# A change to a kernel

A Trainium2 kernel in raw Bass. Each change is traced through the code before it is run; then its result is given, and at the end why.

## The inputs

From the reference program:

~~~python
D_MODEL = 1024
BATCH = 1
SEQ = 256
DEPTH = 2
GRID_W = 64
NA_HEADS = 8
NA_HEAD_DIM = 64
NA_WIDTH = NA_HEADS * NA_HEAD_DIM
NA_KR_MAX = 8
NA_KW = 16
HY_WIDTH = 512
HY_SHORT = 3
HY_POS_BANDS = 16
HY_POS_DIM = 1 + 2 * HY_POS_BANDS
HY_FFN_HIDDEN = 64
HY_DECAY_TARGET = 1e-2
HY_FAST_PCT = 0.3
HY_SLOW_PCT = 1.5
HY_FILTER_SCALE = 0.03
N_BRANCHES = 2
IN_WIDTH = 3 * NA_WIDTH + 3 * HY_WIDTH + N_BRANCHES * D_MODEL
PEER_HEADS = 8
PEER_NKEYS = 128
PEER_N = PEER_NKEYS * PEER_NKEYS
PEER_DKEY = 256
PEER_TOPK = 16
PEER_CHUNK = 128
EPS = 1e-6
kernel_name = "hybrid_na_hyena_peer_encoder"
_drawn_inputs = setup_inputs
def setup_inputs(seed: int = 0) -> dict:
    key = jax.random.key(seed)
    ks = iter(jax.random.split(key, 32))
    def nrm(shape, scale):
        return jax.random.normal(next(ks), shape, jnp.float32) * scale
    return {
        "x": nrm((BATCH, SEQ, D_MODEL), 1.0),
        "norm1_g": 1.0 + nrm((DEPTH, D_MODEL), 0.02),
        "w_in": nrm((DEPTH, D_MODEL, IN_WIDTH), D_MODEL ** -0.5),
        "gate_b": nrm((DEPTH, N_BRANCHES, D_MODEL), 0.02),
        "na_q_g": 1.0 + nrm((DEPTH, NA_HEAD_DIM), 0.02),
        "na_k_g": 1.0 + nrm((DEPTH, NA_HEAD_DIM), 0.02),
        "na_rpb": nrm((DEPTH, NA_HEADS, 2 * NA_KR_MAX - 1, 2 * NA_KW - 1), 0.02),
        "hy_conv_w": nrm((DEPTH, HY_SHORT, 3 * HY_WIDTH), HY_SHORT ** -0.5),
        "hy_conv_b": nrm((DEPTH, 3 * HY_WIDTH), 0.02),
        "hy_w1": nrm((DEPTH, HY_POS_DIM, HY_FFN_HIDDEN), HY_POS_DIM ** -0.5),
        "hy_b1": nrm((DEPTH, HY_FFN_HIDDEN), 0.02),
        "hy_freq": 1.0 + nrm((DEPTH, HY_FFN_HIDDEN), 0.02),
        "hy_w2": nrm((DEPTH, HY_FFN_HIDDEN, HY_FFN_HIDDEN), HY_FFN_HIDDEN ** -0.5),
        "hy_b2": nrm((DEPTH, HY_FFN_HIDDEN), 0.02),
        "hy_w3": nrm((DEPTH, HY_FFN_HIDDEN, 2 * HY_WIDTH), HY_FILTER_SCALE * HY_FFN_HIDDEN ** -0.5),
        "hy_bias": nrm((DEPTH, HY_WIDTH), 1.0),
        "w_up_na": nrm((DEPTH, NA_WIDTH, D_MODEL), NA_WIDTH ** -0.5),
        "w_up_hy": nrm((DEPTH, HY_WIDTH, D_MODEL), HY_WIDTH ** -0.5),
        "w_out": nrm((DEPTH, D_MODEL, D_MODEL), D_MODEL ** -0.5),
        "norm2_g": 1.0 + nrm((DEPTH, D_MODEL), 0.02),
        "peer_wq": nrm((DEPTH, D_MODEL, PEER_HEADS * PEER_DKEY), D_MODEL ** -0.5),
        "peer_subkeys": nrm((DEPTH, PEER_HEADS, 2, PEER_NKEYS, PEER_DKEY // 2), (PEER_DKEY // 2) ** -0.5),
        "peer_u": nrm((DEPTH, PEER_N, D_MODEL), D_MODEL ** -0.5),
        "peer_v": nrm((DEPTH, PEER_N, D_MODEL), D_MODEL ** -0.5),
    }
def setup_inputs(seed=0):
    import zlib
    import numpy as np
    out = dict(_drawn_inputs(seed))
    spreads = {}
    factors = {'gate_b': 8.0,
     'na_q_g': 8.0,
     'na_k_g': 8.0,
     'na_rpb': 8.0,
     'hy_b1': 8.0,
     'hy_freq': 8.0,
     'hy_b2': 8.0,
     'norm2_g': 8.0,
     'peer_wq': 2.918,
     'peer_subkeys': 2.918,
     'peer_u': 3.248,
     'peer_v': 2.905}
    for name, (base, spread) in spreads.items():
        noise = np.random.default_rng([zlib.crc32(name.encode()), seed]).standard_normal(out[name].shape)
        drawn = base * np.exp(spread * noise) if base else spread * noise
        out[name] = __import__('jax').numpy.asarray(drawn.astype(out[name].dtype))
    for name, factor in factors.items():
        out[name] = (out[name] * factor).astype(out[name].dtype)
    return out
~~~

## The kernel

This version passes the check below. Parts that the changes do not touch are left out, as marked.

~~~python
import math
from contextlib import ExitStack
import numpy as np
import concourse.bass as bass
from concourse import mybir
from concourse.alu_op_type import AluOpType as ALU
P = 128
D = 1024
S = 256
DEPTH = 2
GRID_W = 64
ROWS = S // GRID_W
# ... lines 13 to 21 left out
NK = 128
# ... lines 23 to 26 left out
RING = 4
HT = D // 2
T_QK, T_V, T_HY, T_GATE = 0, 8, 12, 24
T_UP, T_OUT, T_WQ, T_U = 40, 48, 56, 72
T_VT = T_U + NK
TILES = T_VT + NK
GROUPS = TILES // RING
HEAD = 2
EDGE = 2
SORTED = 52
ROUTED = 60
# ... lines 38 to 41 left out
TOK = 4
PAIRS = TOK // 2
TGROUPS = S // TOK
LATE = NK - ROUTED
C_G1, C_G2, C_GB, C_QG, C_KG, C_CW, C_CB = 0, 8, 16, 32, 33, 34, 70
N_COLS = 82
QUAD = P // 4
WARM = 17
F32 = mybir.dt.float32
BF16 = mybir.dt.bfloat16
FP16 = mybir.dt.float16
F32R = mybir.dt.float32r
# ... lines 54 to 60 stand in the diff
ROUTE_BANKS = (2, 3, 5, 7)
WEIGHT_SCALE = 2.0 ** 15
TABLE_SCALE = 2.0 ** 12
EXPERT_SCALE = 2.0 ** 8
ROW_SCALE = 2.0 ** 6
PRODUCT_SCALE = ROW_SCALE * TABLE_SCALE
MAGIC = 1.5 * 2.0 ** 23
# ... lines 68 to 73 stand in the diff
    def at(self, layer, count):
        return layer * self.per_layer + count
def encoder_kernel(nc, x_in, stream, subkeys, cols, ffn_cols, w1_in, w2_in, w3_in, skip_in, rpb_in,
                   pos_in, dft_in, decay_in, spread_in, mask_in, mats_in, iota_in, out):
    ctx = ExitStack()
    with ctx:
        def sb(name, shape, dt=F32):
            return ctx.enter_context(nc.sbuf_tensor(name, shape, dt))
        def sem(name):
            return ctx.enter_context(nc.semaphore(name))
        def sig(name, per_layer):
            return Signal(sem(name), per_layer)
        arena_at = (nc.sbuf_base + 31) // 32 * 32
        arena = sb("arena", [P, NK * S])
        ring = sb("ring", [P, RING, D])
# ... lines 89 to 207 left out
        head_loaded = [sem(f"head_loaded{tile}") for tile in range(HEAD)]
        head_hi = [sem(f"head_hi{tile}") for tile in range(HEAD)]
        head_lo = [sem(f"head_lo{tile}") for tile in range(HEAD)]
# ... lines 211 to 213 left out
        x_loaded = [sem(f"x_loaded{b}") for b in range(KT // 2)]
        net_in = sig("net_in", 16 * 4)
        taps_in = sig("taps_in", 16 * 4)
        tables_in = sig("tables_in", 16 * (1 + ROWS))
        table_in = sig("table_in", 16)
        dft_hi_ready = sig("dft_hi_ready", 1)
        dft_lo_ready = sig("dft_lo_ready", 1)
        filters_hi_ready = sig("filters_hi_ready", 4)
        filters_lo_ready = sig("filters_lo_ready", 4)
        z_hi_ready = sig("z_hi_ready", TT)
        z_lo_ready = sig("z_lo_ready", TT)
# ... lines 225 to 232 stand in the diff
        x_summed = sig("x_summed", KT // 2)
        x_kept = sig("x_kept", KT // 2)
        gate_bias_ready = sem("gate_bias_ready")
        raw_hi_ready = sig("raw_hi_ready", 2 * KT)
        raw_ready = sig("raw_ready", 2 * KT)
        sq_ready = sig("sq_ready", KT // 2 + KT)
        sq_used = sig("sq_used", KT // 2 + KT - 1)
        sum_ready = sig("sum_ready", 2)
        ms_done = sig("ms_done", 2)
        root_ready = sig("root_ready", 2)
        h_made = sig("h_made", KT)
# ... lines 244 to 296 left out
        onehot_j_made = sig("onehot_j_made", TGROUPS)
        onehot_ready = sig("onehot_ready", TGROUPS)
        g_done = sig("g_done", TGROUPS)
        g_used = sig("g_used", TGROUPS)
        late_stored = sig("late_stored", LATE)
        v_sum = sig("v_sum", 1)
        early_sum = sig("early_sum", 1)
        sum_by_act = sig("sum_by_act", 3)
        sum_by_dve = sig("sum_by_dve", 1)
        delta_done = sig("delta_done", 4)
        early_turned = sig("early_turned", 0)
        act_chain = sem("act_chain")
# ... lines 309 to 322 stand in the diff
                    sp.dma_start(dst, src).then_inc(signal.sem, 16)
                def offsets(r):
                    qt, p0 = r // 2, (r % 2) * GRID_W
                    small(tables_in, bias[p0:p0 + GRID_W, qt, :, :].rearrange("c h s -> c (h s)"),
                          rpb_in[at, r, :, :, :, :].rearrange("a c h k n -> (a c) (h k n)"))
                if l:
                    sp.wait_ge(x_summed.sem, x_summed.at(l - 1, 1))
                small(net_in, w1[0:POS, :], w1_in[at].rearrange("a p n -> (a p) n"))
                small(net_in, pos[0:POS, :, :], pos_in)
                small(net_in, ffn_col[:, 0:3], ffn_cols[at].rearrange("a p n -> (a p) n"))
                small(net_in, w2, w2_in[at].rearrange("a p n -> (a p) n"))
                def taps(slot):
                    if slot == 0:
                        small(taps_in, spread, spread_in)
                    elif slot == 1:
                        small(taps_in, w3, w3_in[at].rearrange("a p b n -> (a p) b n"))
                    elif slot == 3:
# ... lines 340 to 361 stand in the diff
            def load_half(tile, half):
                columns = slice(half * HT, (half + 1) * HT)
                sp.dma_start(ring[:, tile, columns], stream[tile:tile + 1, :, columns].rearrange("a p n -> (a p) n")
                             ).then_inc((head_loaded[tile], ring_full[tile].sem)[half], 16)
            load_half(0, 0)
            load_x(0)
            load_half(1, 0)
            load_x(1)
            load_x(2)
            load_half(0, 1)
            load_x(3)
            load_half(1, 1)
            sp.dma_start(iota[:, :], iota_in).then_inc(iota_in_sbuf, 16)
            sp.dma_start(mats[:, :, :], mats_in).then_inc(mats_loaded, 16)
            load(2, 2)
            load(3, 3)
            for l in range(DEPTH):
# ... lines 379 to 385 stand in the diff
                sp.dma_start(out[:, two, tokens], xT[:, two, tokens]).then_inc(stored, 16)
            store(1, 0, slice(0, S))
            store(2, 1, slice(0, S))
            for tt in range(TT):
                for b in (2, 3):
                    store(1 + 2 * tt + b, b, slice(tt * P, (tt + 1) * P))
# ... lines 392 to 409 stand in the diff
                        "p a t -> p (a t)"), e_hi[:, n % RING, :], ALU.subtract).then_inc(e_lo_ready.sem, 1)
                with pool.Fori(0, NK // RING) as i:
                    for s in range(RING):
                        expert_low(i, s)
            for l in range(DEPTH):
                pool_layer(l)
        @block.scalar
        def _(act):
            steps = [0]
            def high_wait(l, i, tile):
                slot = ring_full[tile % RING]
                act.wait_ge(slot.sem, slot.at(l, i * 16 + 16 * (tile // RING + 1)))
                if tile >= RING:
                    act.wait_ge(tile_done.sem, tile_done.at(l, i * RING + (tile + 1 - RING)))
                elif l:
                    act.wait_ge(tile_done.sem, tile_done.at(l - 1, TILES + tile + 1 - RING))
            def high_part(l, i, tile):
                high_wait(l, i, tile)
                slot = tile % RING
                nc.scalar.activation(w_hi[:, slot, :], ring[:, slot, :], ACT.Copy, scale=TABLE_SCALE
# ... lines 430 to 437 stand in the diff
                    act.wait_ge(ring_full[tile].sem, 16)
                else:
                    act.wait_ge(head_loaded[tile], 16)
                nc.scalar.activation(w_hi[:, tile, columns], ring[:, tile, columns], ACT.Copy, scale=TABLE_SCALE
                                     ).then_inc(hi_ready.sem if half else head_hi[tile], 1)
            act.dma_start(cols_sb[:, :, :], cols).then_inc(cols_in, 16)
            def act_layer(l):
                n_split = [0]
                col = cols_sb[:, l, :]
                def split_next():
                    n = n_split[0]
                    n_split[0] += 1
                    high_part(l, 0, n)
                    scale_tile(n)
# ... lines 452 to 464 left out
                def copy_tile(tile, m, dst):
                    tile_wait(tile)
                    nc.scalar.activation(dst, bank[m % 4][:, 0:S], ACT.Copy, scale=1.0 / PRODUCT_SCALE
                                         ).then_inc(tile_copied.sem, 1)
                    split_behind(tile)
                def raw_high(n, k, src):
                    gain = (C_G1, C_G2)[n - 1]
                    nc.scalar.activation(raw_hi[n][:, k, :], src, ACT.Copy,
                                         scale=col[:, gain + k:gain + k + 1]).then_inc(raw_hi_ready.sem, 1)
# ... lines 474 to 498 left out
                    act.wait_ge(ms_done.sem, ms_done.at(l, n))
                    if n == 1:
                        nc.scalar.activation(v_rms[:, 0, :], v_ms_ps, ACT.Sqrt, bias=eps_col[:, :])
                    root(norm_tmp, ms_ps, P, root_ready.sem)
                def norm_high(n, pairs):
                    for b in pairs:
                        act.wait_ge(h_made.sem, h_made.at(l, (n - 1) * (KT // 2) + b + 1))
                        nc.scalar.activation(act_hi[:, 2 * b:2 * b + 2, :].rearrange("p a t -> p (a t)"),
                                             h_ps[b % 2][:, :], ACT.Copy).then_inc(h_hi_ready.sem, 1)
                if l:
                    sum_copy(l - 1, 0, 0)
# ... lines 510 to 520 stand in the diff
                else:
                    act.wait_ge(eps_set, 1)
                    load_table(ACT.Copy)
                    head_high(0, 0)
                    act.wait_ge(gains_ready, 1)
                    raw_high_pair(0)
                    head_high(1, 0)
                    raw_high_pair(1)
                    raw_high_pair(2)
                    head_high(0, 1)
                    raw_high_pair(3)
# ... lines 532 to 543 stand in the diff
                for m in range(8):
                    tile_wait(T_QK + m)
                    if m == 2:
                        norm_root(1)
                    nc.scalar.activation(qk_raw[:, m, :], bank[m % 4][:, 0:S], ACT.Copy, scale=1.0 / PRODUCT_SCALE)
                    nc.scalar.activation(qk_sq[:, m, :], bank[m % 4][:, 0:S], ACT.Square, scale=1.0 / PRODUCT_SCALE
                                         ).then_inc(tile_copied.sem, 1)
                    split_behind(T_QK + m)
                    if 4 <= m <= 6:
                        norm_high(1, ((0,), (1, 2), (3,))[m - 4])
                def hyena_in(n):
                    copy_tile(T_HY + n, 8 + n, u_pad[:, n, 1:S + 1])
# ... lines 556 to 566 left out
                for tt in range(TT):
                    nc.scalar.activation(v_tok[:, tt, :], bank[6 + tt][:, :], ACT.Copy,
                                         scale=v_rms[:, 2, tt:tt + 1]).then_inc(v_ready.sem, 1)
                sine(2, h2)
                act.wait_ge(table_in.sem, table_in.at(l, table_in.per_layer))
                nc.scalar.activation(dft_hi, dft[:, 0:2, :, :], ACT.Copy).then_inc(dft_hi_ready.sem, 1)
                for n in range(4):
                    hyena_in(n)
                for n in range(4):
                    act.wait_ge(filters_ready.sem, filters_ready.at(l, n + 1))
                    nc.scalar.activation(filters_hi[:, n, :], filters[:, n // TT, n % TT, :], ACT.Copy
# ... lines 578 to 580 left out
                for ri in range(2):
                    act.wait_ge(spec_done.sem, spec_done.at(l, 2 * ri + 1))
                    nc.scalar.activation(even_part[:, ri, :], bank[4 + 2 * ri][:, :], ACT.Copy
# ... lines 584 to 586 left out
                def gate(m):
                    tile_wait(T_GATE + m)
                    nc.scalar.activation(gates[:, m, :], bank[m % 4][:, 0:S], ACT.Tanh, scale=0.5 / PRODUCT_SCALE,
# ... lines 590 to 600 left out
                def keep_even(ri):
                    act.wait_ge(zf_done.sem, zf_done.at(l, 2 * ri + 1))
                    nc.scalar.activation(z_even[:, ri, :], bank[4 + 2 * ri][:, :], ACT.Copy
# ... lines 604 to 611 left out
                for h in range(NH):
                    gate(2 * h)
                    act.wait_ge(pT_done.sem, pT_done.at(l, h + 1))
                    nc.scalar.activation(probs_T[:, h % 2, :, :], bank[6][:, :].rearrange(
                        "p (k q) -> p k q", k=TT), ACT.Copy).then_inc(pT_ready.sem, 1)
# ... lines 617 to 623 left out
                    if h == NH - 2:
                        for tt in range(TT):
                            act.wait_ge(zt_done.sem, zt_done.at(l, tt + 1))
                            nc.scalar.activation(z_hi[:, tt, :], bank[4 + tt][:, :], ACT.Copy
                                                 ).then_inc(z_hi_ready.sem, 1)
                keep_even(1)
                def merged_high(m):
                    act.wait_ge(merged_sum.sem, merged_sum.at(l, m + 1))
                    dst = act_hi[:, m, :] if m < 4 else merged_hi[:, m - 4, :]
                    nc.scalar.activation(dst, bank[m % 4][:, S:2 * S], ACT.Copy, scale=1.0 / TABLE_SCALE
                                         ).then_inc(merged_hi_ready.sem, 1)
                def mixed_high(ct):
                    act.wait_ge(mixed_made.sem, mixed_made.at(l, ct + 1))
                    nc.scalar.activation(act_hi[:, 4 + ct, :].rearrange("p (t e) -> p e t", e=TT),
                                         bank[4 + ct][:, 0:S].rearrange("p (e t) -> p e t", e=TT), ACT.Copy,
                                         scale=ROW_SCALE).then_inc(mixed_hi_ready.sem, 1)
# ... lines 640 to 649 left out
                split_behind(T_OUT - 1)
                for m in range(8):
                    act.wait_ge(out_sum.sem, out_sum.at(l, m + 1))
                    raw_high(2, m, bank[4 + m % 4][:, 0:S])
                    square_one(m)
                    split_behind(T_OUT + m)
                act.dma_start(subk[:, :, :], subkeys[l:l + 1].rearrange("a p m n -> (a p) m n")
                              ).then_inc(subk_in.sem, 16)
                load_table(ACT.Sqrt)
                norm_root(2)
                for s in range(RING):
                    split_behind(T_WQ + s)
# ... lines 662 to 671 stand in the diff
                    nc.scalar.activation(s_all[:, tt, g * 512:(g + 1) * 512], bank[4 + g][:, :], ACT.Copy,
                                         scale=1.0 / PRODUCT_SCALE).then_inc(score_copied.sem, 1)
                def gelu(i, n, to=None):
                    act.wait_ge(tile_done.sem, tile_done.at(l, i * RING + (T_U + n + 1)))
                    dst = experts[:, bass.ds(i * RING + n, 1), :].rearrange("p a t -> p (a t)")
                    nc.scalar.activation(dst, bank[n % 4][:, 0:S], ACT.Gelu_apprx_tanh, scale=1.0 / PRODUCT_SCALE
                                         ).then_inc(gelu_done.sem, 1)
                def gelus(first, count):
                    with act.Fori(0, count // RING) as i:
                        for s in range(RING):
                            gelu(i, first + s)
                            high_part(l, i, T_U + first + s + RING)
                            scale_tile(T_U + first + s + RING)
                def expert_high(i, n):
                    nc.scalar.activation(e_hi[:, n % RING, :], experts[:, bass.ds(i * RING + n, 1), :].rearrange(
                        "p a t -> p (a t)"), ACT.Copy).then_inc(e_hi_ready.sem, 1)
                def late_gelu(i, n, to=fresh):
                    act.wait_ge(tile_done.sem, tile_done.at(l, i * RING + (T_U + ROUTED + n + 1)))
                    stored_before = n if to is fresh else n - 1
                    if stored_before > 0:
                        act.wait_ge(late_stored.sem, late_stored.at(l, i * RING + stored_before))
                    nc.scalar.activation(to[n % 2], bank[n % 2][:, 0:S], ACT.Gelu_apprx_tanh,
                                         scale=1.0 / PRODUCT_SCALE).then_inc(gelu_done.sem, 1)
                    high_part(l, i, T_U + ROUTED + n + RING)
                    scale_tile(T_U + ROUTED + n + RING)
                load_table(ACT.Gelu_apprx_tanh)
                gelus(0, SORTED - RING)
                load_table(ACT.Exp)
                act.wait_ge(best_ready.sem, best_ready.at(l, 1))
                nc.scalar.activation(expd[:, :, :], expd[:, :, :], ACT.Exp).then_inc(expd_ready.sem, 1)
                load_table(ACT.Gelu_apprx_tanh, 1)
                gelus(SORTED - RING, ROUTED + RING - SORTED)
# ... lines 704 to 712 stand in the diff
                        for first in range(RING):
                            expert_high(0, first)
                    late_gelu(0, n, last_fresh)
                def v_parts(i, n):
                    act.wait_ge(tile_done.sem, tile_done.at(l, i * RING + (T_VT + n + 1)))
                    expert_high(i, n + RING)
                    high_part(l, i, T_VT + n + RING)
                for n in range(RING):
                    if n == 1:
                        act.wait_ge(late_stored.sem, late_stored.at(l, LATE))
                    v_parts(0, n)
                with act.Fori(0, NK // RING - 2) as i:
                    for s in range(RING):
                        v_parts(i, RING + s)
                if l + 1 < DEPTH:
                    for tile in range(HEAD):
                        high_part(l + 1, 0, tile)
            def sum_copy(l, half, tt):
                if half and l == DEPTH - 1:
                    act.wait_ge(early_sum.sem, early_sum.at(l, 1))
                elif half:
                    act.wait_ge(tile_done.sem, tile_done.at(l, TILES))
                else:
                    act.wait_ge(v_sum.sem, v_sum.at(l, 1))
                nc.scalar.activation(v_out[:, 2 * half + tt, :], bank[4 + 2 * half + tt][:, :], ACT.Copy,
                                     scale=1.0 / (EXPERT_SCALE * TABLE_SCALE)).then_inc(sum_by_act.sem, 1)
# ... lines 739 to 742 left out
            act.wait_ge(tile_done.sem, tile_done.at(DEPTH - 1, TILES))
            for j in range(2):
                nc.scalar.activation(v_out[:, 3, j * S:(j + 1) * S], bank[7][:, j * S:(j + 1) * S], ACT.Copy,
                                     scale=1.0 / (EXPERT_SCALE * TABLE_SCALE)).then_inc(sum_by_act.sem, 1)
        @block.vector
        def _(dve):
            count = [0]
            V = nc.vector
            V.memset(eps_col[:, :], EPS).then_inc(eps_set, 1)
            V.memset(w_rest[:, :], 0.0).then_inc(zeros_set, 1)
            def low_part(l, i, tile):
# ... lines 754 to 760 stand in the diff
                    dve.wait_ge(hi_ready.sem, hi_ready.at(0, tile + 1))
                else:
# ... lines 763 to 769 stand in the diff
                    count[0] += 1
                    ins.then_inc(dve_chain, 1)
                    dve.wait_ge(dve_chain, count[0])
                def refine(tmp, src, t, y, n):
                    y0 = tmp[0:n, 1, :]
                    link(V.reciprocal(y0, tmp[0:n, 0, :]))
                    link(V.scalar_tensor_tensor(t, src, EPS, y0, ALU.add, ALU.mult))
                    link(V.scalar_tensor_tensor(t, t, -0.5, y0, ALU.mult, ALU.mult))
                    return V.scalar_tensor_tensor(y, t, 1.5, y0, ALU.add, ALU.mult)
                def raw_low(n, k, src):
                    gain = (C_G1, C_G2)[n - 1]
                    V.scalar_tensor_tensor(raw_lo[n][:, k, :], src, col[:, gain + k:gain + k + 1],
                                           raw_hi[n][:, k, :], ALU.mult, ALU.subtract
# ... lines 783 to 804 left out
                def h_low(n, b):
                    dve.wait_ge(h_hi_ready.sem, h_hi_ready.at(l, (n - 1) * (KT // 2) + b + 1))
                    two = slice(2 * b, 2 * b + 2)
                    V.tensor_tensor(act_lo[:, two, :].rearrange("p a t -> p (a t)"), h_ps[b % 2][:, :],
                                    act_hi[:, two, :].rearrange("p a t -> p (a t)"),
                                    ALU.subtract).then_inc(h_ready.sem, 1)
# ... lines 811 to 823 left out
                def attention_parts(p):
                    dve.wait_ge(pv_done.sem, pv_done.at(l, p + 1))
                    link(V.tensor_scalar(attn_hi[:, p, :], attn_ps[p], 1.0 / TABLE_SCALE, None, ALU.mult))
                    V.scalar_tensor_tensor(attn_lo[:, p, :], attn_ps[p], 1.0 / TABLE_SCALE, attn_hi[:, p, :],
                                           ALU.mult, ALU.subtract).then_inc(attn_ready.sem, 1)
                def sine_argument(n, b):
# ... lines 830 to 833 left out
                    link(V.tensor_scalar(turns, turns, MAGIC, None, ALU.subtract))
# ... lines 835 to 838 left out
                def sum_copy():
                    dve.wait_ge(v_sum.sem, v_sum.at(l - 1, 1))
                    V.tensor_scalar(v_out[:, 1, :], bank[5][:, :], 1.0 / (EXPERT_SCALE * TABLE_SCALE), None, ALU.mult
# ... lines 842 to 867 left out
                    sum_copy()
                else:
                    dve.wait_ge(cols_in, 16)
                    V.tensor_scalar(cols_sb[:, :, 0:2 * KT], cols_sb[:, :, 0:2 * KT], ROW_SCALE, None, ALU.mult
                                    ).then_inc(gains_ready, 1)
                    dve.wait_ge(gains_ready, 1)
                for b0 in (0, 2):
                    for b in (b0, b0 + 1):
                        if l:
                            add_delta(b, delta[b][:, :])
                    for b in (b0, b0 + 1):
# ... lines 879 to 886 stand in the diff
                V.tensor_tensor(norm_tmp[:, 1, :], norm_tmp[:, 0, :], norm_tmp[:, 1, :], ALU.add
# ... lines 888 to 893 stand in the diff
                link(V.scalar_tensor_tensor(v_tmp_ps, v_tmp_ps, -0.5, v_rms[:, 1, :], ALU.mult, ALU.mult))
                V.scalar_tensor_tensor(v_rms[:, 2, :], v_tmp_ps, 1.5, v_rms[:, 1, :], ALU.add, ALU.mult
                                       ).then_inc(v_scale_ready.sem, 1)
                normalised(1, lambda s: None)
                def normalise_qk(n):
                    dve.wait_ge(spread_done.sem, spread_done.at(l, n + 1))
                    gain = C_QG if n < 2 else C_KG
                    V.scalar_tensor_tensor(qk_n[:, 2 * n:2 * n + 2, :].rearrange("p a t -> p (a t)"),
                                           qk_raw[:, 2 * n:2 * n + 2, :].rearrange("p a t -> p (a t)"),
                                           col[:, gain:gain + 1], bank[4 + n][:, :], ALU.mult, ALU.mult
                                           ).then_inc(qk_ready.sem, 1)
# ... lines 905 to 924 left out
                V.tensor_tensor(w3_sd[:, 1, :], w3[:, 0, :], w3[:, 1, :], ALU.subtract
# ... lines 926 to 929 left out
                V.tensor_tensor(dft_lo, dft[:, 0:2, :, :], dft_hi.bitcast(F32), ALU.subtract
# ... lines 931 to 940 left out
                for n in range(4):
                    dve.wait_ge(filters_hi_ready.sem, filters_hi_ready.at(l, n + 1))
                    V.tensor_tensor(filters_lo[:, n, :], filters[:, n // TT, n % TT, :],
                                    filters_hi[:, n, :].bitcast(F32), ALU.subtract
# ... lines 945 to 953 left out
                for ri in range(2):
# ... lines 955 to 959 left out
                    V.tensor_tensor(spectrum[:, ri, 1, :], first, second, ALU.subtract).then_inc(spec_ready.sem, 1)
# ... lines 961 to 1010 left out
                for tt in range(TT):
                    dve.wait_ge(z_hi_ready.sem, z_hi_ready.at(l, tt + 1))
                    V.tensor_tensor(z_lo[:, tt, :], bank[4 + tt][:, :], z_hi[:, tt, :].bitcast(F32), ALU.subtract
                                    ).then_inc(z_lo_ready.sem, 1)
                def mixed_halves(ri):
# ... lines 1016 to 1019 left out
                    if ri:
                        link(V.tensor_tensor(second, second, z_even[:, ri, :], ALU.subtract))
                    else:
                        link(V.tensor_tensor(second, z_even[:, ri, :], second, ALU.subtract))
# ... lines 1024 to 1028 left out
                def times_spectrum(f, re_out, im_out):
                    re, im = bank[4 + f][:, :], bank[6 + f][:, :]
                    link(V.tensor_tensor(re, im, spectrum[:, 1, f, :], ALU.mult))
                    V.tensor_tensor(re_out, prod[:, f, 0, :], re, ALU.subtract)
                    link(V.tensor_tensor(im, im, spectrum[:, 0, f, :], ALU.mult))
                    link(V.tensor_tensor(im_out, prod[:, f, 1, :], im, ALU.add))
                def fold_spectrum():
                    for ri in range(2):
                        first, second = prod[:, 0, ri, :], bank[5 + 2 * ri][:, :]
                        V.tensor_tensor(spec_y[:, ri, ri, :], first, second, ALU.add)
                        ins = V.tensor_tensor(spec_y[:, ri, 1 - ri, :], first, second, ALU.subtract)
# ... lines 1040 to 1059 left out
                def merged_low(m):
                    dve.wait_ge(merged_hi_ready.sem, merged_hi_ready.at(l, m + 1))
                    hi, lo = (act_hi, act_lo) if m < 4 else (merged_hi, merged_lo)
                    V.scalar_tensor_tensor(lo[:, m % 4, :], bank[m % 4][:, S:2 * S], 1.0 / TABLE_SCALE,
                                           hi[:, m % 4, :], ALU.mult, ALU.subtract).then_inc(up_used.sem, 1)
# ... lines 1065 to 1082 left out
                def mixed_low(ct):
                    dve.wait_ge(mixed_hi_ready.sem, mixed_hi_ready.at(l, ct + 1))
                    V.scalar_tensor_tensor(by_parity(act_lo[:, 4 + ct, :]), turned(ct), ROW_SCALE,
                                           by_parity(act_hi[:, 4 + ct, :]), ALU.mult, ALU.subtract
# ... lines 1087 to 1105 left out
                for m in range(8):
# ... lines 1107 to 1112 left out
                    elif m:
# ... lines 1114 to 1117 left out
                def scale_queries(w, s):
                    dve.wait_ge(tile_done.sem, tile_done.at(l, w * RING + (T_WQ + s + 1)))
# ... lines 1120 to 1125 left out
                with dve.Fori(2, (T_U - T_WQ) // RING) as w:
# ... lines 1127 to 1181 left out
                V.tensor_tensor(expd_v, best_v, best_v[:, :, 0:1].to_broadcast(shape), ALU.subtract
# ... lines 1183 to 1197 left out
                for tt in range(TT):
# ... lines 1199 to 1203 left out
                    link(V.tensor_tensor(rest, src[:, 2, :], slotT[:, 2, cols_], ALU.subtract))
# ... lines 1205 to 1248 left out
                    dve.wait_ge(g_used.sem, g_used.at(l, i * RING + BURST))
                    store_late(i, 1)
                    for n in range(BURST):
                        if more:
                            one_hots(i, BURST + n)
                        if n:
                            store_late(i, n + 1)
                for n in range(BURST):
                    one_hots(0, n)
                dve.wait_ge(gelu_done.sem, gelu_done.at(l, ROUTED))
                store_late(0, 0)
# ... lines 1260 to 1272 stand in the diff
            for l in range(DEPTH + 1):
                dve_layer(l)
        @block.tensor
        def _(pe):
            T = nc.tensor
            def pe_layer(l):
# ... lines 1279 to 1285 stand in the diff
                    hi, lo = parts
                    T.matmul(out_, weights(w_hi, tile, j), hi[:, k, :], start=start, stop=False,
                             skip_group_check=True)
                    T.matmul(out_, weights(w_hi, tile, j), lo[:, k, :], start=False, stop=False,
                             skip_group_check=True)
                    return T.matmul(out_, weights(w_lo, tile, j), hi[:, k, :], start=False, stop=stop,
                                    skip_group_check=True)
                def raw_parts(n):
                    return raw_hi[n], raw_lo[n]
                def contract(out_, i, tile, wait=None, parts=(act_hi, act_lo)):
                    parts_ready(i, tile)
# ... lines 1297 to 1329 left out
                def first_parts(tile, half, high):
                    if l or half:
                        (high_ready if high else parts_ready)(0, tile)
                    else:
                        pe.wait_ge((head_hi if high else head_lo)[tile], 1)
# ... lines 1335 to 1345 left out
                def first_second_halves():
# ... lines 1347 to 1351 left out
                    for tile in range(HEAD):
# ... lines 1353 to 1359 left out
                    for tile in range(HEAD):
# ... lines 1361 to 1365 left out
                    for tile in range(HEAD):
# ... lines 1367 to 1385 left out
                if l:
                    for part_rows in (first_high_rows, first_low_rows):
                        for tile in range(HEAD):
# ... lines 1389 to 1395 left out
                for m in range(HEAD, 8):
# ... lines 1397 to 1592 left out
                def query_tile(w, s, wait=None):
                    contract(bank[s % 4][:, 0:S], w, T_WQ + s, wait, (raw_hi[2], raw_lo[2])
# ... lines 1595 to 1599 left out
                with pe.Fori(1, (T_U - T_WQ) // RING) as w:
# ... lines 1601 to 1615 left out
                def u_tile(i, s, first):
                    if first + s >= 4:
                        pe.wait_ge(gelu_done.sem, gelu_done.at(l, i * RING + (first + s - 3)))
                    contract(bank[s % 4][:, 0:S], i, T_U + first + s).then_inc(tile_done.sem, 1)
                def late_tile(i, n):
                    pe.wait_ge(gelu_done.sem, gelu_done.at(l, i * RING + (ROUTED + n - (3 if n < EDGE else 1))))
                    contract(bank[n % 2][:, 0:S], i, T_U + ROUTED + n).then_inc(tile_done.sem, 1)
# ... lines 1623 to 1630 left out
                def v_tile(i, n):
# ... lines 1632 to 1634 left out
                    parts_ready(i, T_VT + n)
                    for half in range(2):
                        if first and half:
                            pe.wait_ge(late_stored.sem, late_stored.at(l, LATE - EDGE))
# ... lines 1639 to 1643 left out
                with pe.Fori(0, SORTED // RING - 1) as i:
# ... lines 1645 to 1651 left out
                with pe.Fori(0, (ROUTED - SORTED) // RING) as i:
                    for s in range(RING):
                        u_tile(i, s, SORTED)
                for n in range(EDGE):
                    late_tile(0, n)
                pe.wait_ge(gelu_done.sem, gelu_done.at(l, ROUTED))
                with pe.Fori(0, TGROUPS // RING) as i:
                    for n in range(BURST):
                        routing_weights(i, n)
                    for n in range(BURST):
                        late_tile(i, n + EDGE)
                for n in range(LATE - EDGE, LATE):
# ... lines 1664 to 1667 left out
                with pe.Fori(0, NK // RING - 2) as i:
# ... lines 1669 to 1675 left out
                v_last(l, NK - 2, 1)
            def v_half(n, half, first, last):
                slot, columns = n % RING, slice(half * HT, (half + 1) * HT)
                for tt in range(TT):
                    tokens = slice(tt * P, (tt + 1) * P)
                    for w_, e_ in ((w_hi, e_hi), (w_lo, e_hi), (w_hi, e_lo)):
                        ins = T.matmul(bank[4 + 2 * half + tt][:, :], e_[:, slot, tokens], w_[:, slot, columns],
                                       start=first and w_ is w_hi and e_ is e_hi, stop=last and e_ is e_lo,
                                       skip_group_check=True)
                    if last and half and tt == 0:
                        ins.then_inc(early_sum.sem, 1)
# ... lines 1687 to 1693 stand in the diff
                elif n == NK - 1:
                    ins.then_inc(v_sum.sem, 1)
            def turn_sums(l, half):
                both = l == DEPTH - 1
                pe.wait_ge(sum_by_act.sem, sum_by_act.at(l, 1 + (half if both else 2 * half)))
                pe.wait_ge(sum_by_dve.sem, sum_by_dve.at(l, 1 + (half if both else 0)))
                for ct in range(4):
                    for tt in range(TT):
                        at = (ct % 2) * S + tt * P
                        ins = T.transpose(delta[2 * half + ct // 2][:, at:at + P],
                                          v_out[:, 2 * half + tt, ct * P:(ct + 1) * P], identity)
                    if ct % 2:
# ... lines 1706 to 1735 left out
    half = np.stack([np.cos(theta.T), -np.sin(theta.T)])[:, 0:P].reshape(2, P, P, TT) / S
# ... lines 1737 to 1744 left out
    for half in range(2):
# ... lines 1746 to 1809 left out
~~~

## The check

Each version is built for the chip and then run in the instruction-level simulator with its race detector on. The run must end, and the outputs must be finite and agree with the reference within bounds. A version can fail by a data race, a semaphore race, a deadlock, NaN or inf, wrong values, a read of memory that it has not written, or a refusal by the build. The simulator fills memory that was never written with NaN and refuses most reads of bytes that still belong to an earlier tile.

## Change 1, to the kernel above

~~~diff
--- before.py
+++ after.py
@@ -54,7 +54,7 @@
 U32 = mybir.dt.uint32
 ACT = mybir.ActivationFunctionType
 AX = mybir.AxisListType.X
-POOL_TILES = T_VT + RING
+VECTOR_HEAD = 6
 LOWEST = -3.0e38
 WEIGHT_PARTS = 2
 BURST = RING
@@ -68,6 +68,14 @@
 TWO_PI_HI = 6.28125
 TWO_PI_LO = 2.0 * math.pi - TWO_PI_HI
 PI_BELOW = 3.1415925
+def made_by_vector(tile):
+    return tile < VECTOR_HEAD or tile >= T_VT
+def scaled_by_pool(tile):
+    return VECTOR_HEAD <= tile < T_U and tile % 2 == 1
+def lows_by_engine(tile):
+    return sum(made_by_vector(t) == made_by_vector(tile) for t in range(tile + 1))
+def scaled_by_scalar(tile):
+    return sum(not made_by_vector(t) and not scaled_by_pool(t) for t in range(tile + 1))
 class Signal:
     def __init__(self, sem, per_layer):
         self.sem, self.per_layer = sem, per_layer
@@ -225,8 +233,10 @@
         subk_in = sig("subk_in", 16)
         ring_full = [sig(f"ring_full{s}", 16 * GROUPS) for s in range(RING)]
         hi_ready = sig("hi_ready", TILES)
-        ring_scaled = sig("ring_scaled", POOL_TILES - HEAD)
-        lo_ready = sig("lo_ready", TILES)
+        ring_scaled = sig("ring_scaled", scaled_by_scalar(TILES - 1))
+        low_by_vector = sig("low_by_vector", lows_by_engine(TILES - 1))
+        low_by_pool = sig("low_by_pool", lows_by_engine(T_VT - 1))
+        pool_scaled = sem("pool_scaled")
         tile_done = sig("tile_done", TILES)
         e_hi_ready = sig("e_hi_ready", NK)
         e_lo_ready = sig("e_lo_ready", NK)
@@ -309,14 +319,21 @@
         dve_chain = sem("dve_chain")
         stored = sem("stored")
         block = ctx.enter_context(nc.Block())
+        def low_wait(eng, l, i, tile):
+            made = low_by_vector if made_by_vector(tile) else low_by_pool
+            eng.wait_ge(made.sem, made.at(l, i * RING + lows_by_engine(tile)))
         @block.sync
         def _(sp):
             def load(n, slot):
                 sp.dma_start(ring[:, slot, :], stream[bass.ds(n, 1), :, :].rearrange("a p n -> (a p) n")
                              ).then_inc(ring_full[slot].sem, 16)
-            def refill(turn, slot):
-                sp.wait_ge(lo_ready.sem, turn * RING + (slot + 1 - RING))
-                load(turn * RING + slot, slot)
+            def refill(l, i, group, slot):
+                tile = (group - 1) * RING + slot
+                if group:
+                    low_wait(sp, l, i, tile)
+                else:
+                    low_wait(sp, l - 1, i, TILES + tile)
+                load(i * RING + (l * TILES + group * RING + slot), slot)
             def layer_loads(l):
                 at = slice(l, l + 1)
                 def small(signal, dst, src):
@@ -340,22 +357,25 @@
                         small(taps_in, skip[0:1, :], skip_in[at, :])
                         small(taps_in, decay[:, :, :], decay_in)
                 for slot in range(RING):
-                    refill(l * GROUPS + 1, slot)
+                    refill(l, 0, 1, slot)
                     taps(slot)
                 for slot in range(RING):
-                    refill(l * GROUPS + 2, slot)
+                    refill(l, 0, 2, slot)
                     if slot == 0:
                         small(table_in, dft, dft_in)
                     elif slot == 2:
                         small(tables_in, mask, mask_in)
                 for r in range(ROWS):
                     for slot in (2 * (r % 2), 2 * (r % 2) + 1):
-                        refill(l * GROUPS + 3 + r // 2, slot)
+                        refill(l, 0, 3 + r // 2, slot)
                         if slot % 2 == 0:
                             offsets(r)
-                with sp.Fori(l * GROUPS + 5, (l + 1) * GROUPS) as turn:
+                with sp.Fori(0, T_VT // RING + 1 - 5) as i:
                     for slot in range(RING):
-                        refill(turn, slot)
+                        refill(l, i, 5, slot)
+                with sp.Fori(0, GROUPS - 1 - T_VT // RING) as i:
+                    for slot in range(RING):
+                        refill(l, i, T_VT // RING + 1, slot)
             def load_x(b):
                 two = slice(2 * b, 2 * b + 2)
                 sp.dma_start(xT[:, two, :], x_in[:, two, :]).then_inc(x_loaded[b], 16)
@@ -379,7 +399,7 @@
                 layer_loads(l)
                 if l + 1 < DEPTH:
                     for slot in range(RING):
-                        refill((l + 1) * GROUPS, slot)
+                        refill(l + 1, 0, 0, slot)
             def store(n, b, tokens):
                 two = slice(2 * b, 2 * b + 2)
                 sp.wait_ge(x_summed.sem, x_summed.at(DEPTH - 1, n))
@@ -392,18 +412,25 @@
             sp.wait_ge(stored, 16 * 6)
         @block.gpsimd
         def _(pool):
-            def scaled_low(l, i, tile):
+            scaled = [0]
+            def pool_low(l, i, tile):
                 slot = tile % RING
-                pool.wait_ge(ring_scaled.sem, ring_scaled.at(l, i * RING + (tile + 1 - HEAD)))
+                if scaled_by_pool(tile):
+                    pool.wait_ge(hi_ready.sem, hi_ready.at(l, tile + 1))
+                    scaled[0] += 1
+                    pool.tensor_scalar(ring[:, slot, :], ring[:, slot, :], TABLE_SCALE, None, ALU.mult
+                                       ).then_inc(pool_scaled, 1)
+                    pool.wait_ge(pool_scaled, scaled[0])
+                else:
+                    pool.wait_ge(ring_scaled.sem, ring_scaled.at(l, i * RING + scaled_by_scalar(tile)))
                 pool.tensor_tensor(w_lo[:, slot, :], ring[:, slot, :], w_hi[:, slot, :], ALU.subtract
-                                   ).then_inc(lo_ready.sem, 1)
+                                   ).then_inc(low_by_pool.sem, 1)
             def pool_layer(l):
-                pool.wait_ge(lo_ready.sem, lo_ready.at(l, HEAD))
-                for tile in range(HEAD, RING):
-                    scaled_low(l, 0, tile)
-                with pool.Fori(1, POOL_TILES // RING) as i:
+                for tile in range(VECTOR_HEAD, T_U):
+                    pool_low(l, 0, tile)
+                with pool.Fori(0, NK // RING) as i:
                     for s in range(RING):
-                        scaled_low(l, i, s)
+                        pool_low(l, i, T_U + s)
                 def expert_low(i, n):
                     pool.wait_ge(e_hi_ready.sem, e_hi_ready.at(l, i * RING + (n + 1)))
                     pool.tensor_tensor(e_lo[:, n % RING, :], experts[:, bass.ds(i * RING + n, 1), :].rearrange(
@@ -430,8 +457,9 @@
                                      ).then_inc(hi_ready.sem, 1)
             def scale_tile(tile):
                 slot = tile % RING
-                nc.scalar.activation(ring[:, slot, :], ring[:, slot, :], ACT.Copy, scale=TABLE_SCALE
-                                     ).then_inc(ring_scaled.sem, 1)
+                if not made_by_vector(tile) and not scaled_by_pool(tile):
+                    nc.scalar.activation(ring[:, slot, :], ring[:, slot, :], ACT.Copy, scale=TABLE_SCALE
+                                         ).then_inc(ring_scaled.sem, 1)
             def head_high(tile, half):
                 columns = slice(half * HT, (half + 1) * HT)
                 if half:
@@ -510,11 +538,9 @@
                     raw_high_pair(0)
                     raw_high_pair(1)
                     high_part(l, 0, 2)
-                    scale_tile(2)
                     sum_copy(l - 1, 1, 0)
                     sum_copy(l - 1, 1, 1)
                     high_part(l, 0, 3)
-                    scale_tile(3)
                     square_pair(0)
                     raw_high_pair(2)
                     raw_high_pair(3)
@@ -532,12 +558,10 @@
                     head_high(1, 1)
                     square_pair(0)
                     high_part(l, 0, 2)
-                    scale_tile(2)
                 square_pair(1)
                 square_pair(2)
                 if not l:
                     high_part(l, 0, 3)
-                    scale_tile(3)
                 square_pair(3)
                 load_table(ACT.Sqrt)
                 n_split[0] = RING
@@ -662,10 +686,9 @@
                 for s in range(RING):
                     split_behind(T_WQ + RING + s)
                     norm_high(2, (s,))
-                with act.Fori(2, (T_U - T_WQ) // RING) as w:
-                    for s in range(RING):
-                        high_part(l, w, T_WQ + s + RING)
-                        scale_tile(T_WQ + s + RING)
+                for tile in range(T_WQ + 3 * RING, T_U + RING):
+                    high_part(l, 0, tile)
+                    scale_tile(tile)
                 for n in range(8):
                     tt, g = n // 4, n % 4
                     act.wait_ge(score_done.sem, score_done.at(l, n + 1))
@@ -704,9 +727,11 @@
                 act.wait_ge(route_done.sem, route_done.at(l, 1))
                 for n in range(EDGE):
                     late_gelu(0, n)
-                with act.Fori(0, TGROUPS // RING) as i:
+                with act.Fori(0, TGROUPS // RING - 1) as i:
                     for s in range(RING):
                         late_gelu(i, EDGE + s)
+                for n in range(LATE - EDGE - RING, LATE - EDGE):
+                    late_gelu(0, n)
                 for n in range(LATE - EDGE, LATE):
                     if n == LATE - EDGE:
                         act.wait_ge(g_used.sem, g_used.at(l, TGROUPS))
@@ -754,7 +779,7 @@
                 slot = tile % RING
                 dve.wait_ge(hi_ready.sem, hi_ready.at(l, i * RING + (tile + 1)))
                 V.scalar_tensor_tensor(w_lo[:, slot, :], ring[:, slot, :], TABLE_SCALE, w_hi[:, slot, :],
-                                       ALU.mult, ALU.subtract).then_inc(lo_ready.sem, 1)
+                                       ALU.mult, ALU.subtract).then_inc(low_by_vector.sem, 1)
             def head_low(tile, half):
                 columns = slice(half * HT, (half + 1) * HT)
                 if half:
@@ -763,7 +788,7 @@
                     dve.wait_ge(head_hi[tile], 1)
                 V.scalar_tensor_tensor(w_lo[:, tile, columns], ring[:, tile, columns], TABLE_SCALE,
                                        w_hi[:, tile, columns], ALU.mult, ALU.subtract
-                                       ).then_inc(lo_ready.sem if half else head_lo[tile], 1)
+                                       ).then_inc(low_by_vector.sem if half else head_lo[tile], 1)
             def dve_layer(l):
                 col = cols_sb[:, min(l, DEPTH - 1), :]
                 def link(ins):
@@ -879,8 +904,12 @@
                         raw_low_pair(b)
                         if not l:
                             head_low(b % 2, b // 2)
+                        elif b % 2:
+                            low_part(l, 0, HEAD + b // 2)
                 for b in range(KT // 2):
                     add_squares(b, pair_sum, bank[6 + b % 2][:, :])
+                    if not l and b % 2:
+                        low_part(l, 0, HEAD + b // 2)
                     if l:
                         V.tensor_copy(x_pair(b), delta[b][:, :]).then_inc(x_kept.sem, 1)
                 dve.wait_ge(sq_used.sem, sq_used.at(l, KT // 2))
@@ -888,6 +917,8 @@
                                 ).then_inc(sum_ready.sem, 1)
                 V.memset(u_pad[:, :, 0:1], 0.0)
                 V.memset(u_pad[:, :, S + 1:S + 2], 0.0)
+                for tile in range(RING, VECTOR_HEAD):
+                    low_part(l, 0, tile)
                 inverse_rms(1)
                 link(V.reciprocal(v_rms[:, 1, :], v_rms[:, 0, :]))
                 link(V.scalar_tensor_tensor(v_tmp_ps, v_ms_ps, EPS, v_rms[:, 1, :], ALU.add, ALU.mult))
@@ -1260,13 +1291,15 @@
                 with dve.Fori(0, TGROUPS // RING - 1) as i:
                     burst(i, True)
                 burst(TGROUPS // RING - 1, False)
+                low_part(l, 0, T_VT)
                 store_late(0, LATE - 3)
-                dve.wait_ge(lo_ready.sem, lo_ready.at(l, POOL_TILES))
+                low_part(l, 0, T_VT + 1)
                 for n in range(LATE - EDGE, LATE):
                     store_late(0, n, last_fresh)
-                with dve.Fori(0, (TILES - POOL_TILES) // RING) as i:
+                    low_part(l, 0, T_VT + RING + n - LATE)
+                with dve.Fori(1, NK // RING) as i:
                     for s in range(RING):
-                        low_part(l, i, POOL_TILES + s)
+                        low_part(l, i, T_VT + s)
                 if l + 1 < DEPTH:
                     for tile in range(HEAD):
                         low_part(l + 1, 0, tile)
@@ -1279,7 +1312,7 @@
                 def high_ready(i, tile):
                     pe.wait_ge(hi_ready.sem, hi_ready.at(l, i * RING + (tile + 1)))
                 def parts_ready(i, tile):
-                    pe.wait_ge(lo_ready.sem, lo_ready.at(l, i * RING + (tile + 1)))
+                    low_wait(pe, l, i, tile)
                 def weights(part_, tile, k):
                     return part_[:, tile % RING, k * P:(k + 1) * P]
                 def product(out_, tile, j, k, start, stop, parts=(act_hi, act_lo)):
@@ -1687,7 +1720,7 @@
                 return ins
             def v_last(l, n, half):
                 pe.wait_ge(e_lo_ready.sem, e_lo_ready.at(l, n + 1))
-                pe.wait_ge(lo_ready.sem, lo_ready.at(l, T_VT + n + 1))
+                low_wait(pe, l, 0, T_VT + n)
                 ins = v_half(n, half, False, n == NK - 1)
                 if half:
                     ins.then_inc(tile_done.sem, 1)
~~~

### Trace

1. Hunks in order.
- `VECTOR_HEAD = 6` replaces `POOL_TILES` (204). Four helpers assign each tile's low part and its scaling to an engine.
- `lo_ready` splits into `low_by_vector` and `low_by_pool`, and `pool_scaled` is new. `ring_scaled` gets a new total.
- `low_wait` picks the semaphore by tile.
- SP `refill` is rewritten, and its loop is cut in two.
- Pool: `pool_low` scales odd tiles 7..71 in `ring` itself, and the `HEAD` wait goes.
- ACT: `scale_tile` becomes conditional. The explicit `scale_tile(2)`/`(3)` calls go, the query loop is unrolled, and the last late trip is peeled.
- DVE: `low_part` for tiles 2..5 and 200..203 is added, and the `POOL_TILES` wait goes.
- PE: `parts_ready` and `v_last` use `low_wait`.

2. Totals. T_U=72, T_VT=200, TILES=328, GROUPS=82. Vector tiles are 0..5 and 200..327, so 134. Pool tiles are 6..199, so 194. Odd tiles 7..71 number 33, so ACT scales 161.
- Pool issues 66 static lows plus 32*4=128, which is 194.
- DVE issues 2+2+2 at the start, 4 around the late stores and 31*4=124 in the loop, which is 134.
- ACT scales even tiles 6..70 (33) and 72..199 (128), which is 161.

All three agree with `per_layer`, so layer 1 starts at the right base.

3. Does each count name its tile? In layer 0, `head_low(b % 2, b // 2)` increments `low_by_vector` at b=2 (tile 0) and b=3 (tile 1). The squares loop then makes tile 2 at b=1 and tile 3 at b=3, followed by tiles 4 and 5. In layer 1, tiles 0 and 1 come at the end of the previous layer, 2 and 3 in the raw loop, then 4 and 5. At the end the order is 200, 201, then 202 and 203 from `T_VT + RING + n - LATE` at n=66, 67, then `dve.Fori(1, 32)` from 204. The order rises throughout. Each semaphore has a single incrementing engine, so no foreign increment can meet a wait.

4. SP refills. Group 1 waits for vector lows 1..4. Group 2 waits for vector 5, 6 and pool 1, 2.
- First loop, 46 trips: group 5 slot 0 waits for tile 16, pool count 11. The last trip is group 50, tile 196: 180+11=191, and 196-5=191.
- Second loop, 31 trips: group 51 waits for tile 200, vector 7. Group 81 waits for tile 320: 120+7=127, and 6+121=127.
- Group 0 of layer 1 waits on tiles 324..327, counts 131..134 of layer 0.

Load index `i * RING + (l * TILES + group * RING + slot)` peaks at 120+328+204+3=655, inside 656 tiles. No loop crosses the maker boundary.

5. Is any tile scaled twice or never? Vector-made tiles multiply by `TABLE_SCALE` inside `low_part`, and `scale_tile` skips them. For tile 7, ACT skips and Pool scales after `hi_ready.at(l, 8)`, so ACT's read of unscaled `ring` has finished. Pool then waits on its own `pool_scaled` before subtracting, which closes the read-after-write. `scaled[0]` runs 1..66 over both unrolled layers. For tile 8, `scaled_by_scalar(8)` = 2 (tiles 6, 8). For tile 72 it is 67-33=34, then 34+s+4i, reaching 161 at tile 199. The multiply is by a power of two in fp32 SBUF with an immediate, and Pool may touch SBUF.

6. ACT loops with a static condition inside. `gelus` covers tiles 76..135, where `scaled_by_pool` is false for every trip. The two edge gelus cover 136, 137. `Fori(0, 15)` covers n=2..61, tiles 138..197. The peeled n=62..65 handle 198..201: the first two scaled, 200 and 201 not. n=66, 67 handle 202 and 203 unscaled. The unrolled query range is 68..75, the same tiles as the old loop's w=2, 3.

7. Can the slots be overwritten early? DVE writing `w_lo` slot 0 for tile 200 follows Pool's tile 196. `high_wait` demands `tile_done` 197, and PE reached that only after `low_by_pool` for 196. At tile 6, Pool follows DVE's tile 2 by the same chain. Reloading `ring` slot 3 after tile 7 waits for Pool's subtract, which is behind its scale.

8. Deadlock at the layer start? In layer 0, DVE waits for hi 2 after `add_squares(1)`, and ACT issues it right after `square_pair(0)`, before `square_pair(1)`. Does `add_squares(1)` need `square_pair(1)`? It does. ACT reaches it with hi 2 already issued, and it needs at most `sq_used` from `add_squares(0)`. Hi 3 is issued before `square_pair(3)`, and DVE wants it after `add_squares(3)`. In layer 1, hi 2 follows `raw_high_pair(1)`, needing `tile_done` 327 of the old layer. `pe_layer` ends with `v_last(l, NK - 2, 1)`, which gives it, without `add_delta(2)`. Hi 3 precedes `raw_high_pair(3)`, which DVE needs first anyway.

9. DVE lows 4 and 5 stand before `inverse_rms(1)`. Hi 4 needs tile 0 finished, hi 5 tile 1. ACT's `split_behind` body is left out. Yet the last such call, on tile 63, must leave 68 as the next tile, so it splits up to tile+4: m=0 gives hi 4 and m=1 gives hi 5, both before `norm_root(1)` at m=2. `sum_ready` was incremented before these lows, so that increment is not held. No cycle appears.

10. Deadlock at the late end? The bursts, with the one store before them, store indices 0..64. Low 200 waits for high 200 in `late_gelu(0, 64)`, which asks for `late_stored` 64, already met. Store 65 is next. Low 201 comes with `late_gelu(65)`, asking for 65, met. `late_gelu(66)` with `last_fresh` asks for 65. DVE then stores 66 and waits for high 202. `late_gelu(67)` asks for 66, met by stores 0..65. PE's `late_tile(66)` asks for gelu count 125, met after gelu 64. All these waits can be met.

11. Does Pool's earlier finish expose something? `expert_low(0)` used to follow `ring_scaled` of tile 203, hence `late_gelu(67)`. Now it follows tile 199 and `e_hi_ready`. ACT issues `expert_high` only after `g_used` reaches 64, so the `experts` columns read are the ones ACT reads then. Could `e_lo` share bytes with `fresh`, whose store 65 is no longer ahead? Its allocation is left out. PE's wait on `late_stored` 66 before the second halves (banks 6, 7) suggests `fresh` is in PSUM, which Pool could not write. Nothing printed shows an overlap.

12. Small DMAs on SP: `dft` now follows DVE low 4 and `skip`/`decay` follow low 3. Both still imply the ACT high part of that tile. For layer 1 the `x_summed` wait comes first and implies that all `e_lo` parts of the previous layer have been made. PE waits: `v_last` at n=127 asks for vector 134. `query_tile`, `u_tile` and `late_tile` stay in 56..199, all pool-made, so `i * RING` stays linear.

13. Weighing. Counts, slots and waits agree. The riskiest new access is Pool's in-place write of `ring`, closed by `pool.wait_ge(hi_ready.sem, hi_ready.at(l, tile + 1))` and by the `pool_scaled` wait. Remaining doubt is unseen aliasing of `e_lo` and two more semaphores than before. The forecast is a pass.

Verdict before the run: it passes the check (chance of passing: 86 in 100).

### Result

The version passed the check. It also gave the right result on a Trainium2 chip.

## Why change 1 passed

A near version failed with a data race:

~~~text
RaceCondition: Single-core race (core 0)
READ(ring) without proper synchronization with prior op WRITE(ring) which is Activation instruction #643, but this READ is only synchronized with Activation instructions through #642.
Prior Instruction I-1700 : ACT Activation out=[dt.float32@ring_set:[[4096, 128], [1, 1024]]] in=[dt.float32@ring_set:[[4096, 128], [1, 1024]], 0, 4096, 0] func=ActivationFunctionType.Copy  update:S[ring_scaled]++1
[cut]
~~~

From that version to this one:

~~~diff
--- before.py
+++ after.py
@@ -728,7 +728,9 @@
                 for n in range(EDGE):
                     late_gelu(0, n)
-                with act.Fori(0, TGROUPS // RING) as i:
+                with act.Fori(0, TGROUPS // RING - 1) as i:
                     for s in range(RING):
                         late_gelu(i, EDGE + s)
+                for n in range(LATE - EDGE - RING, LATE - EDGE):
+                    late_gelu(0, n)
                 for n in range(LATE - EDGE, LATE):
                     if n == LATE - EDGE:
~~~

The easiest place to break was ACT's late loop. `scale_tile` tests `made_by_vector(tile)` in Python, once per traced body, so one answer serves every trip. In `act.Fori(0, TGROUPS // RING)` the traced tiles are 138 to 141, so the scaling is always emitted. On trip 15 the body reaches tiles 198 to 201. Tiles 200 and 201 belong to DVE, whose `low_part` waits only for `hi_ready` and multiplies by `TABLE_SCALE` itself.

`for n in range(LATE - EDGE - RING, LATE - EDGE):` gives n = 62 to 65 their real numbers. ACT then scales 198 and 199 and leaves 200 and 201 alone.

The near version kept all 16 trips. Its message fits: `READ(ring)` is ordered through #642, likely the high part, but not #643, the in-place ACT write that updates `ring_scaled`. The reader is not named; it is likely DVE's low part of tile 200.

Ordering alone would have left both tiles scaled twice, and `ring_scaled` would gain 163 per layer against 161 (neither seen in a run). The deciding rule comes from the code. That engines run in parallel unless a semaphore orders them is the Trainium skill's architecture page.

The trace in hindsight. The forecast was right. Step 6 decided it: "The peeled n=62..65 handle 198..201: the first two scaled, 200 and 201 not." That is the place where the near version raced, though step 13 put the greater risk on Pool's write to `ring`. Recounted: 134, 194 and 161 per layer, load index 655, `pool_scaled` 66, `late_stored` 64, 65, 65 and 66. Step 8 leans on the unprinted bodies of `add_squares` and `square_pair`, step 9 infers `split_behind`, step 10 relies on the hidden part of the bursts, and step 11 guesses where `fresh` lies. The pass settles for the simulator the doubts over `e_lo` aliasing and the two extra semaphores; the chip result was also right.

To carry over. When a helper chooses its work by a Python test on a tile number inside a runtime `Fori`, compute the real tile of the last trip. If it crosses the boundary of the test, the trip can be peeled or the loop cut at the boundary; left as it is, one engine may do work that another engine's wait does not cover.
